# A change to a kernel

A Trainium2 kernel in raw Bass. Each change is traced through the code before it is run; then its result is given, and at the end why.

## The inputs

From the reference program:

~~~python
D_MODEL = 1024
BATCH = 1
SEQ = 512
DEPTH = 4
N_MIXERS = 3
EPS = 1e-6
N_GLA = (DEPTH + 2) // 3
N_SGU = (DEPTH + 1) // 3
N_FOX = DEPTH // 3
GLA_HEADS = 4
GLA_DK = D_MODEL // (2 * GLA_HEADS)
GLA_DV = D_MODEL // GLA_HEADS
GLA_KD = GLA_HEADS * GLA_DK
GLA_VD = GLA_HEADS * GLA_DV
GLA_RANK = 16
GLA_NORMALIZER = 16.0
GLA_CHUNK = 64
GLA_IN = 2 * GLA_KD + 2 * GLA_VD + GLA_RANK
SGU_WIDTH = D_MODEL
SGU_GROUPS = 4
SGU_GDIM = SGU_WIDTH // SGU_GROUPS
SGU_CHUNK = 128
SGU_IN = 3 * SGU_WIDTH
FOX_HEADS = 16
FOX_DH = 64
FOX_AD = FOX_HEADS * FOX_DH
FOX_BLOCK = 128
FOX_IN = 4 * FOX_AD + FOX_HEADS
FORGET_BIAS_INIT = 2.0
DEPTH_2 = 2
N_MIXERS_2 = 2
NEG_INF = -1e30
MIX_WIDTH = D_MODEL
TOK_WIDTH = 3 * MIX_WIDTH // 4
MEM_WIDTH = MIX_WIDTH // 4
DILATED_GROUPS = ((128, 1), (512, 4), (2048, 16))
ATT_HEAD_DIM = 64
ATT_HEADS = TOK_WIDTH // ATT_HEAD_DIM
HEADS_PER_GROUP = ATT_HEADS // len(DILATED_GROUPS)
BAND_BLOCK = 64
REL_BUCKETS = 32
REL_MAX_DIST = 1024
def setup_inputs(seed=0):
    out = dict(first_inputs(seed))
    for name, value in second_inputs(seed + 1).items():
        if name != "x":
            out[name + "_2"] = value
    return out
def setup_inputs(seed=0):
    import zlib
    import numpy as np
    out = dict(_drawn_inputs(seed))
    spreads = {}
    factors = {'fox_b_f': 75.176, 'dn_out_norm_2': 19.72, 'fox_g_q': 3.718, 'fox_g_k': 3.915}
    for name, (base, spread) in spreads.items():
        noise = np.random.default_rng([zlib.crc32(name.encode()), seed]).standard_normal(out[name].shape)
        drawn = base * np.exp(spread * noise) if base else spread * noise
        out[name] = jnp.asarray(drawn.astype(out[name].dtype))
    for name, factor in factors.items():
        out[name] = (out[name] * factor).astype(out[name].dtype)
    return out
~~~

## The kernel

This version passes the check below. Parts that the changes do not touch are left out, as marked.

~~~python
from contextlib import ExitStack
import concourse.bass as bass
from concourse import mybir
F32 = mybir.dt.float32
F32R = mybir.dt.float32r
I8 = mybir.dt.int8
BF16 = mybir.dt.bfloat16
ALU = mybir.AluOpType
ACT = mybir.ActivationFunctionType
AX = mybir.AxisListType.X
P = 128
S = 512
TT = S // P
# ... lines 14 to 21 left out
GH, GDK, GDV = 4, 128, 256
# ... lines 23 to 40 left out
def program(nc, io, out):
    ctx = ExitStack()
    with ctx:
# ... lines 44 to 49 left out
        PS = ctx.enter_context(nc.psum_tensor("PS", [P, 8, 512], F32))
        x = sb("x", [P, TT, D])
        with nc.sbuf_tensor("hT_a", [P, KT, S], F32) as hT_a, nc.sbuf_tensor("hT_b", [P, KT, S], F32) as hT_b:
            pass
        hT_hi = sb("hT_hi", [P, KT, S], F32R)
        hT_lo = sb("hT_lo", [P, KT, S], F32R)
# ... lines 56 to 64 left out
        ident = sb("ident", [P, P])
# ... lines 66 to 80 left out
        w_used = sem("w_used")
# ... lines 82 to 136 left out
        def sp_chunk(n):
            if n >= NS:
                nc.sync.wait_ge(w_used, n - NS + 1)
# ... lines 140 to 150 left out
        def act_feed(upto):
            for n in range(fed.act, min(upto + 1, len(chunks))):
                m = width(n)
                nc.scalar.wait_ge(w_landed[n % NS], landed_at[n])
                if n >= NS:
                    nc.scalar.wait_ge(w_used, n - NS + 1)
                nc.scalar.activation(w_hi[:, n % NS, :, 0:m], w_raw[:, n % NS, :, 0:m], ACT.Copy).then_inc(w_hidone, 1)
            fed.act = max(fed.act, upto + 1)
        def dve_feed(upto):
            for n in range(fed.dve, min(upto + 1, len(chunks))):
                m = width(n)
                nc.vector.wait_ge(w_hidone, n + 1)
                nc.vector.tensor_tensor(w_lo[:, n % NS, :, 0:m], w_raw[:, n % NS, :, 0:m],
                                        w_hi[:, n % NS, :, 0:m].bitcast(F32), ALU.subtract).then_inc(w_lodone, 1)
            fed.dve = max(fed.dve, upto + 1)
        def ahead(b):
            return b.last + NS - 1
# ... lines 168 to 181 left out
        def pe_block(b, forms, a_hi, a_lo, act_ready=None):
            if b.before:
                nc.tensor.wait_ge(ps_evac, b.before.ev)
            for c in range(b.n):
# ... lines 186 to 192 left out
                mm.then_inc(w_used, 1)
# ... lines 194 to 231 left out
        add_vec("b_a", io["gla_b_a"].rearrange("l (r p) -> (l r) p", p=P), 2 * GH)
# ... lines 233 to 272 left out
        def pool_setup():
# ... lines 274 to 281 left out
            then_pool(pool.memset(ident[:], 0.0))
            pool.affine_select(out=ident[:], in_=ident[:], compare_op=ALU.not_equal, fill=1.0, base=0,
                               pattern=[[-1, P]], channel_multiplier=1).then_inc(consts, 1)
            then_pool(pool.memset(lvl[:], 0.0))
            for l, s in enumerate(LEVELS):
# ... lines 287 to 289 left out
                then_pool(pool.affine_select(out=a, in_=a, compare_op=ALU.is_ge, fill=0.0, base=0,
                                             pattern=[[-2 * s, nb], [0, s]], channel_multiplier=1))
                last = pool.affine_select(out=a, in_=a, compare_op=ALU.is_ge, fill=0.0, base=s - 1,
# ... lines 293 to 296 left out
        def pe_setup():
            nc.tensor.wait_ge(consts, 3)
            nc.tensor.wait_ge(vec_landed, 16 * (len(vec_src) + 2))
            nc.tensor.transpose(PS[:, 7, P:P + NCONV], conv_rows, ident[0:NCONV, 0:NCONV])
            nc.tensor.transpose(PS[:, 7, 0:NVEC], vrows[0:NVEC, :], ident[0:NVEC, 0:NVEC]).then_inc(vecT_done, 1)
# ... lines 302 to 307 left out
        def dve_setup():
# ... lines 309 to 311 left out
            nc.vector.tensor_copy(identr[:], ident[0:32, 0:32])
# ... lines 313 to 336 left out
        first = ExitStack()
# ... lines 338 to 397 left out
        def dve_mod(s, lo, hi):
            for i in range(lo, min(hi, KT * len(mod_columns(s)))):
                if i == 0:
                    nc.vector.wait_ge(m_row, mod_rows(s))
                m = mod_columns(s)[i // KT][1]
                acc = macc[:, m * BW:(m + 1) * BW]
                n = (s - 1) * NMC + i
                nc.vector.wait_ge(p_landed[n % MS], 16 * (n // MS + 1))
                nc.vector.scalar_tensor_tensor(out=acc, in0=mraw[:, n % MS, 0, :], scalar=cond[:, i % KT:i % KT + 1], in1=acc,
                                               op0=ALU.mult, op1=ALU.add).then_inc(m_used, 1)
                nc.vector.wait_ge(m_used, n + 1)
        def dve_paced(s, chunk, lo, hi, per):
            for i in range(lo, hi, per):
                dve_feed(chunk + (i - lo) // per)
                dve_mod(s, i, min(i + per, hi))
# ... lines 413 to 468 left out
        def pre_pe(q, banks_free, nt, place):
            for w in banks_free:
                nc.tensor.wait_ge(*w)
            for t in range(nt):
                nc.tensor.wait_ge(q.pre.xnd, q.tb + t + 1)
                for k in range(KT):
                    mm = nc.tensor.transpose(place(k)[:, t * P:(t + 1) * P], q.xn[:, t, k * P:(k + 1) * P], ident[:])
                mm.then_inc(q.pre.tr, 1)
        def trans_pe(cur, nxt, L):
# ... lines 478 to 485 left out
            def out_half(t, h):
                for e, (n, c) in enumerate(cur.ob.win[h]):
# ... lines 488 to 492 left out
                    if t == TT - 1:
                        mm.then_inc(w_used, 1)
                if t < TT - 1 and h:
                    mm.then_inc(trans.out, 1)
            def turn(t):
                t_.wait_ge(trans.xn, n0 + t + 1)
                for k in range(KT):
                    mm = t_.transpose(PS[:, 2 * t + k // 4, (k % 4) * P:(k % 4 + 1) * P], nxt.xn[:, t, k * P:(k + 1) * P], ident[:])
                mm.then_inc(trans.tr, 1)
            if cur:
                early = cur.ob.body[0:4 if cur.mid else 2]
                ready, late = (z.before for z in sorted(cur.ob.half, key=lambda z: z.before.ev))
                for e, (n, h, c) in enumerate(cur.ob.body):
# ... lines 506 to 510 left out
                    if e >= len(early):
                        for t in range(TT):
                            mm = out_pass(n, h, c, t)
                        mm.then_inc(w_used, 1)
# ... lines 515 to 521 left out
                    if e == len(early) - 1:
                        if cur.mid:
                            t_.wait_ge(*cur.g_ready)
                        for n, h, c in early:
                            for t in (0, 1):
                                mm = out_pass(n, h, c, t)
                            mm.then_inc(w_used, 1)
# ... lines 529 to 541 left out
            def unit(u, c0, c1, js=range(4)):
                for c in range(c0, c1):
# ... lines 544 to 558 left out
                    if u == (1 if nxt.halves else TT - 1):
                        mm.then_inc(w_used, 1)
# ... lines 561 to 582 left out
        def trans_act(cur, nxt, L):
            a = nc.scalar
            n0 = TT * L
            def squares(t):
                if t < TT - 1:
                    a.wait_ge(trans.out, (TT - 1) * (L - 1) + t + 1)
                else:
                    a.wait_ge(w_used, cur.ob.last + 1)
# ... lines 591 to 594 left out
            def xsquares(t):
                if cur:
                    a.wait_ge(x_done, n0 - TT + t + 1)
                elif t == 0:
# ... lines 599 to 615 left out
            if not nxt:
                act_feed(cur.ob.last)
# ... lines 618 to 620 left out
            if not cur:
# ... lines 622 to 624 left out
                act_feed(f)
                spread(0)
                act_feed(f + 1)
                spread(1)
                act_bands()
                act_feed(f + 3)
# ... lines 631 to 633 left out
            act_feed(f + 1)
# ... lines 635 to 643 left out
            act_feed(f + 2)
            xsquares(3)
            act_feed(f + 3)
            spread(2)
            spread(3)
        def trans_dve(cur, nxt, L):
# ... lines 650 to 668 left out
            def split(t):
                ts = slice(t * P, (t + 1) * P)
                v.wait_ge(trans.ev, n0 + t + 1)
                th = tmp[:].rearrange("p (k s) -> p k s", s=P)
                then_dve(v.tensor_copy(hT_hi[:, :, ts], th))
                v.tensor_tensor(hT_lo[:, :, ts], th, hT_hi[:, :, ts].bitcast(F32), ALU.subtract).then_inc(trans.sp, 1)
# ... lines 675 to 704 left out
        gla_s = sig("gla", "lowTd wa2 lg lab b_done e ex kq pe_e dg cp kxs kv s o rstd on ot at0 dec qx fm fe szd")
        def gla_layer(i, j):
            q = Group(gla_s)
            q.os, os_at = operand_split, KT * i
# ... lines 709 to 715 stand in the diff
                           b=([P, 2, S],), lowT=([GRANK, S],), wa2=([GRANK, GH * GDK],), z=([P, GH, S],))
            r.lowT, r.wa2 = early.lowT, early.wa2
            q.xn = region(f"gla{j}x", xn=([P, TT, D],)).xn
# ... lines 719 to 721 left out
            V0, Q, K, Z0, V1, Z1 = wb
# ... lines 723 to 727 left out
            NE = 8
            g_small = w.rearrange("(k p) n -> p k n", p=P)[:, :, 6 * BW:6 * BW + GRANK]
            heads = [(h, GH * j + h) for h in range(GH)]
# ... lines 731 to 733 left out
            units = [(Z0, 0), (Z0, 1), (Z0, 2), (Z0, 3), (V1, 0), (V1, 1), (V1, 2), (V1, 3), (Z1, 0), (Z1, 1), (Z1, 2), (Z1, 3)]
            def unit_bank(u):
                return (7, 2, 7)[u % 3]
            def unit_made(u):
                b, n = units[u]
                return (w_used, b.last + 1) if n == 3 else (q.fm, 9 * j + 3 * (u // 4) + n + 1)
# ... lines 740 to 742 left out
            def turned(g):
                return 0 if g % GH == GH - 1 else 3
# ... lines 745 to 755 left out
            def pe():
                pe_ = nc.tensor
                def part(b, forms, c):
                    pe_.wait_ge(w_lodone, b.first + c + 1)
# ... lines 760 to 762 left out
                    mm.then_inc(w_used, 1)
                pe_block(Q, T_forms(Q), hT_hi, hT_lo)
                pe_.wait_ge(ps_evac, V0.ev)
                small_project(2 * j, GRANK)
                k_forms = [T_forms(K)[f] for f in (0, 2, 3, 1)]
                pe_.wait_ge(q.lowTd, j + 1)
                part(K, k_forms, 0)
                pe_.wait_ge(ps_evac, Q.ev)
                pe_.wait_ge(q.wa2, 16 * (j + 1))
                for h, g in heads:
                    pe_.matmul(PS[:, LB[h], :], r.wa2[:, h * GDK:(h + 1) * GDK], r.lowT[:], start=True, stop=True).then_inc(q.lg, 1)
                for c in range(1, K.n):
                    part(K, k_forms, c)
                def finish():
                    pe_.wait_ge(q.szd, KT * (j + 1))
                    pe_mod(i + 1, (2, 3, 1))
                q.mid = finish
                def fill(u, s0, s1):
                    b, n = units[u]
                    bank = unit_bank(u)
                    form = ("tok", bank, natural_tile, n, 0, BW) if b is V1 else ("T", bank, n * P)
                    for s in range(s0, s1):
                        c, k = s // CK, s % CK
                        if k == 0 and n == 0:
                            pe_.wait_ge(w_lodone, b.first + c + 1)
                        mm = form_pass(form, b.first + c, c, k, hT_hi, hT_lo, s == 0, s == KT - 1)
                        if n == 3 and k == CK - 1:
                            mm.then_inc(w_used, 1)
                    if n < 3 and s1 == KT:
                        mm.then_inc(q.fm, 1)
                def turn(g):
                    pe_.wait_ge(q.on, g + 1)
                    if g % GH:
                        pe_.wait_ge(q.szd, 2 * g)
                    for t in range(TT):
# ... lines 798 to 803 stand in the diff
                        pe_.wait_ge(q.kxs, g)
# ... lines 805 to 811 stand in the diff
                        if c >= 2:
                            pe_.wait_ge(q.cp, c - 1)
                        if l:
# ... lines 815 to 821 stand in the diff
                            if h:
# ... lines 823 to 833 stand in the diff
                        if l == 5 and h:
                            turn(g - 1)
                    if g:
                        pe_.wait_ge(q.szd, 2 * g)
                    if h == 2:
                        pe_.wait_ge(*unit_taken(7))
                    for t in range(3):
                        mm = pe_.matmul(PS[:, 3 + t // 2, (t % 2) * GDV:(t % 2 + 1) * GDV], r.KXT[:, t, :],
                                        r.v[:, t, h * GDV:(h + 1) * GDV], start=True, stop=True)
                    mm.then_inc(q.kv, 1)
                    if g:
                        pe_.wait_ge(q.on, g)
                    pe_.wait_ge(q.cp, NE * (g + 1))
                    pe_.wait_ge(q.qx, g + 1)
                    for t in range(TT):
                        o = PS[:, 5 + t // 2, (t % 2) * GDV:(t % 2 + 1) * GDV]
                        mm = pe_.matmul(o, r.AT[:, t, :], r.v[:, t, h * GDV:(h + 1) * GDV], start=True, stop=t == 0)
                        if t:
                            pe_.wait_ge(q.s, 3 * g + t)
                            mm = pe_.matmul(o, r.QX[:, t * P:(t + 1) * P], r.St[:, t - 1, :], start=False, stop=True)
                    mm.then_inc(q.o, 1)
                fill(11, 0, KT)
                turn(heads[-1][1])
                pe_.wait_ge(*unit_taken(11))
            def act():
                a = nc.scalar
                act_feed(ahead(V0))
                a.wait_ge(w_used, V0.last + 1)
                a.activation(r.v[:, :, 0:BW], PS[:, 0:4, :], ACT.Copy).then_inc(ps_evac, 1)
                act_feed(ahead(Q))
                a.wait_ge(w_used, Q.last + 1)
                a.activation(r.qT[:], PS[:, 4:8, :], ACT.Copy, scale=float(GDK) ** -0.5).then_inc(ps_evac, 1)
                act_feed(ahead(Q) + 1)
                if i == 0:
                    a.wait_ge(band_flat, 16)
                for h, g in heads:
                    a.wait_ge(q.lg, g + 1)
                    ins = a.activation(z_[:, h, :], PS[:, LB[h], :], ACT.Abs, bias=vcol("b_a", GH * j + h, 1))
                then_act(ins)
# ... lines 873 to 881 stand in the diff
                    src = PS[:, unit_bank(u), :]
                    if b is V1:
                        ins = a.activation(r.v[:, n, BW:2 * BW], src, ACT.Copy)
                    else:
                        ins = a.activation(r.szT[:, n + (4 if b is Z1 else 0), :], src, ACT.Silu)
# ... lines 887 to 890 left out
                        then_act(a.activation(ajunk[:, 0:GDV], PS[:, 5 + t // 2, (t % 2) * GDV:(t % 2 + 1) * GDV], ACT.Square,
                                              scale=float(GDV) ** -0.5, accum_out=stat[:, 40 + t:41 + t]))
                    a.activation(stat[:, 44:48], stat[:, 40:44], ACT.Sqrt, bias=eps[:]).then_inc(q.rstd, 1)
# ... lines 894 to 909 stand in the diff
                                a.wait_ge(q.kv, g)
                            a.activation(r.KXT[:].rearrange("p t s -> p (t s)"), PS[:, 2, :], ACT.Copy).then_inc(q.kxs, 1)
                        if l == 2:
                            if g:
                                a.wait_ge(q.o, g)
                            if h == 0:
                                a.wait_ge(q.b_done, GH * (j + 1))
                            a.activation(r.dec[:], b_(h).rearrange("p (t s) -> p t s", t=TT)[:, :, P - 1], ACT.Exp,
                                         scale=1 / 16).then_inc(q.dec, 1)
# ... lines 919 to 924 stand in the diff
                act_feed(ob.first + 5)
            def feed_at(h, l):
                return [Z0.first + n for n, at in enumerate([None] * 6 + [(1, 2), (1, 3), (1, 4), (1, 5), (2, 5), (2, 6), (2, 7), (3, 0)])
                        if at == (h, l)]
            def pool():
                p = nc.gpsimd
                pool_mod(i + 1, 28)
                for h, g in heads:
                    p.wait_ge(q.b_done, g + 1)
# ... lines 934 to 947 stand in the diff
                            continue
                        s = LEVELS[l - 1]
                        ev = e.rearrange("p (n z s) -> p n z s", z=2, s=s)
                        bv = b_(h).rearrange("p (n z s) -> p n z s", z=2, s=s)
                        ref = bv[:, :, 0, s - 1:s].to_broadcast([P, S // (2 * s), s])
# ... lines 953 to 957 left out
                        elif h and l < 3:
                            mod_loads(p, i + 1, 25 + 6 * h + l, 26 + 6 * h + l)
            def dve():
                v = nc.vector
# ... lines 962 to 970 stand in the diff
                    then_dve(v.tensor_scalar(b_(h), PS[:, LB[h], :], vcol("b_a", GH * j + h, 1), 0.0, ALU.add, ALU.min))
                    then_dve(v.tensor_tensor(b_(h), b_(h), z_[:, h, :], ALU.subtract))
                    for t in range(TT):
                        ts = slice(t * P, (t + 1) * P)
# ... lines 975 to 982 stand in the diff
                    if g % GH:
                        v.wait_ge(q.ot, g)
                    then_dve(v.reciprocal(stat[:, 52:56], stat[:, 44:48]))
                    for t in range(TT):
                        ins = v.tensor_scalar(r.o[:, t, :], PS[:, 5 + t // 2, (t % 2) * GDV:(t % 2 + 1) * GDV],
                                              stat[:, 52 + t:53 + t], None, ALU.mult)
                    ins.then_inc(q.on, 1)
                def gate(h, g):
                    v.wait_ge(q.ot, g + 1)
                    for f in range(2):
                        k = 2 * h + f
                        v.wait_ge(*szT_taken(k))
# ... lines 995 to 1001 stand in the diff
                        v.tensor_tensor(hT_lo[:, k, :], r.szT[:, k, :], hT_hi[:, k, :].bitcast(F32), ALU.subtract).then_inc(q.os, 1)
                for h, g in heads:
                    def copy_level(l):
                        c = NE * g + l
                        v.wait_ge(*((q.pe_e, c + 1) if l else (q.dg, g + 1)))
                        mask = ident[:].bitcast(mybir.dt.int32) if l == 0 else lvl[:, l - 1, :]
                        if l == 0 and g:
                            v.wait_ge(q.o, g)
                        if c:
                            v.wait_ge(q.cp, c)
                        v.copy_predicated(r.AT[:], mask.unsqueeze(1).to_broadcast([P, TT, P]),
# ... lines 1013 to 1019 stand in the diff
                            continue
                        s = LEVELS[l - 1]
                        ev = e.rearrange("p (n z s) -> p n z s", z=2, s=s)
                        for z, a in ((0, r.kT), (1, r.qT)):
# ... lines 1024 to 1030 stand in the diff
                        for n in feed_at(h, l):
                            dve_feed(n)
                        if l in (1, 2, 3, 5, 7):
                            s = 24 + 6 * h + (1, 2, 3, 5, 7).index(l)
                            dve_mod(i + 1, s, s + 1)
                        if l == 4 and h:
                            normalise(g - 1)
                        if l == 6 and h:
                            gate(h - 1, g - 1)
                    copy_level(NE - 1)
                    v.wait_ge(q.kv, g + 1)
                    for t in range(3):
                        kv = PS[:, 3 + t // 2, (t % 2) * GDV:(t % 2 + 1) * GDV]
                        if t == 0:
                            ins = v.tensor_copy(r.St[:, 0, :], kv)
                        else:
                            ins = v.scalar_tensor_tensor(out=r.St[:, t, :], in0=r.St[:, t - 1, :], scalar=r.dec[:, t:t + 1],
                                                         in1=kv, op0=ALU.mult, op1=ALU.add)
# ... lines 1049 to 1059 stand in the diff
                operand(3)
                dve_feed(ob.first + 5)
                dve_modfin(i + 1, (2, 3, 1))
            return Group(q=q, load=load, pe=pe, act=act, pool=pool, dve=dve)
        def sgu_layer(i, j):
# ... lines 1065 to 1067 left out
            r = region(f"sgu{j}", v=([P, TT, D],), usT=([P, KT, S],), zt=([P, 4, S],), cst=([P, KT, P],),
# ... lines 1069 to 1072 left out
            V0, V1, U0, Z0, U1, Z1 = wb
            for b, last in ((U0, V0), (Z0, U0), (U1, Z0), (Z1, U1)):
                b.half, b.before = 0, last
            ob = add_out(io["sgu_w_out"][j])
            ob.half[0].before, ob.half[1].before = V1, Z1
# ... lines 1078 to 1093 left out
            def pe():
# ... lines 1095 to 1100 left out
                def part(b, c0, c1):
                    for c in range(c0, c1):
# ... lines 1103 to 1106 left out
                        mm.then_inc(w_used, 1)
# ... lines 1108 to 1115 left out
                for g in range(SG):
                    mm = t_.transpose(PS[:, 4, g * P:(g + 1) * P], r.ws[:, g, :], ident[:])
# ... lines 1118 to 1132 left out
                pe_block(Z1, T_forms(Z1), hT_hi, hT_lo)
                t_.wait_ge(q.gated, KT)
            def act():
                a = nc.scalar
                for n, b in enumerate(wb):
                    act_feed(ahead(b))
                    a.wait_ge(w_used, b.last + 1)
# ... lines 1140 to 1142 left out
                    elif b in (U0, U1):
                        f = 0 if b is U0 else 4
                        a.activation(r.usT[:, f:f + 4, :], src, ACT.Gelu_apprx_tanh).then_inc(ps_evac, 1)
                    else:
                        if b is Z1:
# ... lines 1148 to 1152 left out
            def pool():
                def mask():
                    nc.gpsimd.wait_ge(q.ws_in, 16)
                    nc.gpsimd.affine_select(out=r.ws[:], in_=r.ws[:], compare_op=ALU.is_ge, fill=0.0, base=0,
                                            pattern=[[0, SG], [-1, P]], channel_multiplier=1).then_inc(q.ws_masked, 1)
                pool_mod(i + 1, after_two=mask)
            def dve():
# ... lines 1160 to 1188 left out
                dve_mod(i + 1, 25, 27)
# ... lines 1190 to 1209 left out
                dve_paced(i + 1, ahead(Z1) - 3, 41, 47, 2)
                dve_mod(i + 1, 47, 48)
                dve_feed(ahead(Z1))
                v.wait_ge(w_used, Z1.last + 1)
                v.wait_ge(q.us, 1)
                v.wait_ge(q.gated, KT)
                for k in range(KT):
                    u = r.usT[:, k, :]
                    if k >= 4:
                        if k == 4:
                            v.wait_ge(ps_evac, Z1.ev)
# ... lines 1221 to 1227 left out
        su = sig("su", "sc ttr ex scl pt pts pv po")
# ... lines 1229 to 1267 left out
        def fox_layer(i, j):
            q = Group(fox_s)
            q.sc, q.ttr, q.ex, q.scl, q.pt, q.pts, q.pv = su.sc, su.ttr, su.ex, su.scl, su.pt, su.pts, su.pv
# ... lines 1271 to 1275 left out
            r = region(f"fox{j}", qT=([P, KT, S],), kT=([P, KT, S],), v=([P, TT, D],), szT=([P, KT, S],),
                       F=([FH, S],), FR=([P, 3, S],), cm=([P, P],),
# ... lines 1278 to 1288 left out
            V0, Q0, K0, Q1, K1, V1, Z0, Z1 = wb
# ... lines 1290 to 1298 left out
            decay_rows = nc.dram_tensor("decay_rows", (FH, S), F32, kind="Internal").ap()
            def row_load(h):
                nc.sync.dma_start(r.FR[:, h % 3, :], bass.AP(decay_rows.tensor, h * S, [[0, P], [1, S]])).then_inc(FR_in[h % 3], 16)
# ... lines 1302 to 1326 left out
            def pe():
                t_ = nc.tensor
                def part(b, c0, c1):
                    if c0 == 0 and b.before:
                        t_.wait_ge(ps_evac, b.before.ev)
                    for c in range(c0, c1):
                        t_.wait_ge(w_lodone, b.first + c + 1)
                        for form in T_forms(b) if b in (Z0, Z1) else tok_forms(b):
                            for k in range(CK):
                                mm = form_pass(form, b.first + c, c, k, hT_hi, hT_lo, c == 0 and k == 0, c == b.n - 1 and k == CK - 1)
                        mm.then_inc(w_used, 1)
                def upright(x):
                    t_.wait_ge(lens.nrm, TT * x + TT)
                    s = bank_set(normed[x])
                    for t in range(TT):
                        for c in range(4):
                            mm = t_.transpose(PS[:, s + c, t * P:(t + 1) * P], tok(x)[:, t, c * P:(c + 1) * P], ident[:])
# ... lines 1344 to 1354 left out
                part(Z1, 0, 4)
# ... lines 1356 to 1360 left out
                def scores(u):
# ... lines 1362 to 1368 left out
                    t_.matmul(o, (hT_a if h % 2 else r.qT)[:, h // 2, t * P:n], r.kT[:, h // 2, 0:n], start=True, stop=False)
                    t_.matmul(PS[:, u % 3, t * P:n], r.unit[:], r.mask[:], start=False, stop=True).then_inc(q.sc, 1)
                def turn(u):
# ... lines 1372 to 1375 left out
                    for k in range(t + 1):
                        mm = t_.transpose(PS[:, 3 + u % 2, k * P:(k + 1) * P], pb(u)[:, k * P:(k + 1) * P], ident[:])
# ... lines 1378 to 1389 left out
                for u in range(len(units) + 2):
                    if u + 1 < len(units):
                        scores(u + 1)
                    if u == 1:
                        t_.wait_ge(ps_evac, Z1.ev)
# ... lines 1395 to 1399 left out
            def act():
                a = nc.scalar
                def decays():
# ... lines 1403 to 1408 left out
                    then_act(a.activation(z, z, ACT.Exp, scale=-1.0))
# ... lines 1410 to 1418 left out
                for n, b in zip(kinds, wb):
                    if b is Q0:
                        act_feed(ahead(b) - 2)
                        decays()
                    act_feed(ahead(b))
                    a.wait_ge(w_used, b.last + 1)
                    s = bank_set(b)
                    src = PS[:, s:s + 4, :]
                    if b in normed:
                        x = normed.index(b)
                        lengths(x, s)
                        act_feed(ahead(b) + 2)
                        a.wait_ge(lens.sum, x + 1)
                        a.activation((r.qT, r.kT)[x % 2][:, 4 * (x // 2):4 * (x // 2) + 4, :], src, ACT.Identity,
                                     scale=r.gains[:, x % 2:x % 2 + 1]).then_inc(ps_evac, 1)
                    elif n < 6:
# ... lines 1435 to 1444 left out
                for u, (h, t) in enumerate(units):
                    a.wait_ge(q.ttr, u + 1)
                    p = pb(u)[:, 0:(t + 1) * P]
                    a.activation(p, p, ACT.Exp, scale=-1.0, bias=r.st[:, u % 3, 0:1], accum_out=r.st[:, u % 3, 1:2]).then_inc(q.ex, 1)
# ... lines 1449 to 1451 left out
            def pool():
# ... lines 1453 to 1456 left out
                p.affine_select(out=r.cm[:], in_=r.cm[:], compare_op=ALU.is_ge, fill=NEG, base=0,
# ... lines 1458 to 1460 left out
                p.wait_ge(w_used, Z1.last + 1)
                for k in range(NP):
                    then_pool(p.tensor_copy(hT_a[64:P, k, :], r.qT[64:P, k, :]))
                    p.memset(r.qT[64:P, k, :], 0.0).then_inc(q.pad, 1)
# ... lines 1465 to 1467 left out
            def dve():
# ... lines 1469 to 1491 left out
                for m, b in enumerate(wb):
# ... lines 1493 to 1500 left out
                    dve_mod(i + 1, KT * m, KT * m + KT)
                v.wait_ge(q.cm, 1)
                v.tensor_copy(r.unit[:], ident[:])
                v.tensor_copy(r.mask[:], r.cm[:]).then_inc(q.cmb, 1)
                def scale(u):
                    h, t = units[u]
                    v.wait_ge(q.ex, u + 1)
# ... lines 1508 to 1548 left out
        def softmax_units(units, u0, s0, p0, buf):
# ... lines 1550 to 1553 left out
            def pe(gate, late=None, between=None):
# ... lines 1555 to 1559 left out
                def turn(w):
                    t_.wait_ge(*((su.scl, w.norm_n) if w.norm else (su.ex, w.u + 1)))
                    if w.u >= 2:
                        t_.wait_ge(su.pts, w.u - 1)
                    for k in range(w.n // P):
                        mm = t_.transpose(PS[:, 3 + w.u % 2, k * P:(k + 1) * P], Pb[:, w.u % 3, k * P:(k + 1) * P], ident[:])
# ... lines 1566 to 1589 left out
            def act(out_view, between=None):
# ... lines 1591 to 1600 left out
                for u, w in enumerate(units):
                    a.wait_ge(su.ttr, w.u + 1)
                    p = Pb[:, w.u % 3, 0:w.n]
                    a.activation(p, p, ACT.Exp, scale=-1.0, bias=w.nm, accum_out=w.den).then_inc(su.ex, 1)
# ... lines 1605 to 1614 left out
            def dve(between=None):
                v = nc.vector
                def scale(w):
                    if not w.norm:
                        return
                    v.wait_ge(su.ex, w.u + 1)
# ... lines 1621 to 1648 left out
        def att_layer(l):
# ... lines 1650 to 1653 left out
            r = region("att", qk=([P, 12, S],), v=([P, TT, 3 * AHG * 64],), qm=([P, 2, S],), mk=([P, 2, ML],),
                       mv=([P, 2, ML],), B0=([P, AHG, 3 * P],), B1=([P, AHG, P],), B2=([P, AHG, P],), zero=([P, ML],),
                       oT=([P, KT, S],), P=([P, 3, 3 * P],), PT=([P, 2, 3 * P],), nd=([P, 2, AH, TT],), W=([P, TT, AH],), own=([P, TT],),
# ... lines 1657 to 1719 left out
            def pe():
                t_ = nc.tensor
                def part(b, forms, c0, c1):
                    if c0 == 0 and b.before:
                        t_.wait_ge(ps_evac, b.before.ev)
                    for c in range(c0, c1):
# ... lines 1726 to 1729 left out
                        mm.then_inc(w_used, 1)
# ... lines 1731 to 1745 left out
                def weight_rows(n):
# ... lines 1747 to 1750 left out
                    for c in range(2):
                        for t in range(TT):
                            mm = t_.matmul(PS[64 * c:64 * c + 64, 7, t * P:(t + 1) * P],
                                           r.W[:, t, 2 * n + c:2 * n + c + 1].to_broadcast([P, 64]), ident[:], start=True, stop=True)
# ... lines 1755 to 1764 left out
            def act():
# ... lines 1766 to 1773 left out
                def block_done(b):
                    act_feed(ahead(b))
                    a.wait_ge(w_used, b.last + 1)
# ... lines 1777 to 1782 left out
                act_feed(ahead(qk1) - 2)
# ... lines 1784 to 1806 left out
                def between(u):
                    if u == NU + 2:
                        a.wait_ge(q.e1, 1)
                        a.activation(r.Ex, r.Ex, ACT.Exp, scale=-1.0).then_inc(q.e2, 1)
# ... lines 1811 to 1822 left out
            def dve():
                v = nc.vector
                dve_feed(ahead(qk0))
                v.tensor_reduce(out=r.own[:], in_=ident[:].rearrange("p (j t) -> p t j", t=TT), op=ALU.add, axis=AX)
# ... lines 1827 to 1831 left out
                v.tensor_copy(hf[:, 1, :].rearrange("p (c r) -> p c r", r=4), ident[:].unsqueeze(2).to_broadcast([P, P, 4]))
# ... lines 1833 to 1879 left out
        def ffn_layer(l, m):
# ... lines 1881 to 1883 left out
            r = region(f"ffn{m}", hi=([P, FT, S], F32R), lo=([P, FT, S], F32R), sg=([P, 2, S],))
# ... lines 1885 to 1899 left out
            def act():
                a = nc.scalar
                for n, b in enumerate(wb):
                    act_feed(ahead(b))
                    a.wait_ge(w_used, b.last + 1)
# ... lines 1905 to 1935 left out
        scr_t = nc.dram_tensor("dn_t", (2 * NH, P, S), F32, kind="Internal").ap()
        def dn_layer(l):
# ... lines 1938 to 1944 left out
            q.xm, q.pc, q.xe, q.te, q.tm, q.ym = su.sc, su.ttr, su.ex, su.pts, su.pt, su.pv
# ... lines 1946 to 1953 left out
            r, m_, a_, d_ = overlays(
                "dn", dict(qkvT=([P, 3 * HP, S],), szT=([P, HP, S],), oT=([P, 2, S],), low=([P, TT, 24],),
# ... lines 1956 to 1958 left out
                dict(hi=([P, KT, ML], F32R), lo=([P, KT, ML], F32R), raw=([P, 4, S],), qm=([P, 2, S],), qmo=([P, 2, S],),
                     mk=([P, 2, ML],), mv=([P, 2, ML],), zero=([P, 2, ML],)),
                dict(N=([P, NA, 2, S],), two=([P, 2, S],), P=([P, 3, ML],)),
                dict(keep=([P, NA, 2, S],), U=([P, 2, S],), v=([P, 2, S],), TT=([P, 2, S],), AT=([P, 2, 2, S],),
                     Tm=([P, S],)))
# ... lines 1964 to 2067 left out
            def solved_out(e, g):
                for k in range(2 * GN[g]):
                    for c in range(TT):
                        p0 = 16 * k + 4 * c
                        dst = bass.AP(scr_t.tensor, (2 * NA * g + k) * P * S + c * P, [[32 * S + 32, 4], [S, 32], [1, 32]])
# ... lines 2073 to 2087 left out
            def lower(e, g):
                return e.affine_select(out=sub[g].W, in_=sub[g].W, compare_op=ALU.is_ge, fill=0.0, base=0,
# ... lines 2090 to 2094 left out
            def pe():
                t_ = nc.tensor
                def part(b, forms, c0, c1, a_hi=hT_hi, a_lo=hT_lo, ready=None):
                    if c0 == 0 and b.before:
                        t_.wait_ge(ps_evac, b.before.ev)
                    for c in range(c0, c1):
# ... lines 2101 to 2106 left out
                        mm.then_inc(w_used, 1)
                def chunk_matrix(h, banks):
# ... lines 2109 to 2115 left out
                    for c in range(TT):
                        t_.matmul(PS[:, b1_, cs(c)], r.g[:, c, NH + k:NH + k + 1].to_broadcast([P, P]), r.ntri[:], start=True, stop=False)
                        mm = t_.matmul(PS[:, b1_, cs(c)], r.lnb[:, c, NH + k:NH + k + 1].to_broadcast([P, P]), ident[:],
# ... lines 2119 to 2136 left out
                def upright(n):
                    for c in range(TT):
                        mm = t_.transpose(PS[:, 7, cs(c)], r.qkvT[:, n, cs(c)], ident[:])
# ... lines 2140 to 2170 left out
                def turn(h, n):
                    for d in range(2 if n < 2 else 1):
# ... lines 2173 to 2182 left out
                        for c in range(TT):
                            mm = t_.transpose(PS[:, 2 + d, cs(c)], Tm(h, d)[:, cs(c)], ident[:])
                        mm.then_inc(q.tm, 1)
                def recur(h, c, hop):
                    k = HO[h]
                    for d in range(2):
# ... lines 2189 to 2199 left out
                        elif hop == 1:
                            if c:
                                t_.wait_ge(q.rr, B.rr + j + 1)
                            elif d == 0:
# ... lines 2204 to 2210 left out
                        else:
                            if c == 0 and d == 0:
                                if h:
                                    t_.wait_ge(q.oy, B.oy + 3 * h - 2)
                                t_.matmul(PS[:, 6, :], r.zr[0:1, :], r.zr[0:1, 0:1].to_broadcast([1, S]), start=True, stop=False)
# ... lines 2216 to 2230 left out
                def length_rows(h):
                    t_.wait_ge(q.oy, B.oy + 3 * h + 2)
                    for c in range(TT):
                        mm = t_.matmul(PS[:, 7, cs(c)], stat[:, 44 + c:45 + c].to_broadcast([P, P]), ident[:], start=True, stop=True)
# ... lines 2235 to 2348 left out
            def act():
                a = nc.scalar
                def raw_out(b, n):
                    a.wait_ge(w_used, b.last + 1)
# ... lines 2353 to 2367 left out
                def decay_exp(h):
                    for d in range(2):
                        a.wait_ge(q.nd, B.nd + 2 * h + d + 1)
                        a.activation(Nt(h, d), Nt(h, d), ACT.Exp).then_inc(q.nx, 1)
# ... lines 2372 to 2386 left out
                a.wait_ge(w_used, zb.last + 1)
# ... lines 2388 to 2406 left out
                a.wait_ge(w_used, kv.last + 1)
# ... lines 2408 to 2416 left out
                a.activation(r.beta[:], r.lnb[:], ACT.Exp).then_inc(q.gact, 1)
# ... lines 2418 to 2429 left out
                a.wait_ge(w_used, qm.last + 1)
# ... lines 2431 to 2439 left out
                for h in range(NH + 1):
                    inv, rec = h < NH, h > 0
                    p = h % 2
                    def rows_exp(d):
# ... lines 2444 to 2446 left out
                        a.activation(ajunk[:] if d == 0 else qg_at(h), PS[:, 2 + d, :], ACT.Exp).then_inc(q.eg, 1)
# ... lines 2448 to 2478 left out
                    if inv:
                        turned_out(h, 1)
                        for d in range(2):
                            D_ = d_.AT[:, p, d, :]
                            a.activation(D_, D_, ACT.Exp).then_inc(q.Dx, 1)
# ... lines 2484 to 2497 left out
            def pool():
# ... lines 2499 to 2504 left out
                p.dma_start(bass.AP(scr_t.tensor, 0, [[S, P], [P * S, 2 * NH], [1, S]]),
                            m_.zero[:].rearrange("p a s -> p (a s)").unsqueeze(1).to_broadcast([P, 2 * NH, S])).then_inc(q.wout, 16)
# ... lines 2507 to 2860 left out
~~~

## The check

Each version is built for the chip and then run in the instruction-level simulator with its race detector on. The run must end, and the outputs must be finite and agree with the reference within bounds. A version can fail by a data race, a semaphore race, a deadlock, NaN or inf, wrong values, a read of memory that it has not written, or a refusal by the build. The simulator fills memory that was never written with NaN and refuses most reads of bytes that still belong to an earlier tile. The race detector takes semaphore waits and drains, with what follows from them, as order. Queue order serves between TensorE's matmuls and transposes, except in the row-tile case below; on another engine it does not order a compute instruction's write after an earlier compute instruction's read, whatever the distance. It also counts as data races, when nothing orders them, two engines on one PSUM bank and 32-partition quadrant, reads included; two matmuls from different row tiles of one tiling mode into one bank and quadrant; and two Pool instructions in which different Q7 cores both read or both write the same 16 partitions, the cores being counted from each operand's start partition. A wait on an engine's compute instruction covers its earlier compute instructions. Most reads of SBUF or PSUM bytes last written under another tensor's name are refused, padding included.

## Change 1, to the kernel above

~~~diff
--- before.py
+++ after.py
@@ -709,7 +709,7 @@
             norm_front(q, i)
             q.st = stat
             r = region(f"gla{j}", qT=([P, GH, S],), kT=([P, GH, S],), v=([P, TT, D],), szT=([P, KT, S],),
-                       b=([P, GH, S],), E=([P, 2, S],),
+                       b=([P, GH, S],), E=([P, 3, S],),
                        AT=([P, TT, P],), QX=([P, S],), KXT=([P, TT, P],), St=([P, 3, GDV],), o=([P, TT, GDV],),
                        dec=([P, TT],))
             early = region(f"gla{j}e", qT=([P, GH, S],), kT=([P, GH, S],), v=([P, TT, D],), szT=([P, KT, S],),
@@ -798,6 +798,8 @@
                         for f in range(2):
                             mm = pe_.transpose(PS[:, turned(g) + f, t * P:(t + 1) * P], r.o[:, t, f * P:(f + 1) * P], ident[:])
                     mm.then_inc(q.ot, 1)
+                pe_.wait_ge(q.b_done, GH * j + 1)
+                fill(0, 0, 3)
                 for h, g in heads:
                     pe_.wait_ge(q.kq, NE * g + 1)
                     if g:
@@ -805,7 +807,7 @@
                     if h:
                         pe_.wait_ge(*unit_taken(3 * h - 2))
                     for t in range(TT):
-                        mm = pe_.transpose(PS[:, 2, t * P:(t + 1) * P], r.E[:, 0, t * P:(t + 1) * P], ident[:])
+                        mm = pe_.transpose(PS[:, 2, t * P:(t + 1) * P], r.E[:, NE * g % 3, t * P:(t + 1) * P], ident[:])
                     mm.then_inc(q.pe_e, 1)
                     for l in range(NE):
                         c = NE * g + l
@@ -815,7 +817,7 @@
                             pe_.wait_ge(q.kq, c + 1)
                         for t in range(TT):
                             ts = slice(t * P, (t + 1) * P)
-                            a, m = (r.kT[:, h, ts], r.qT[:, h, ts]) if l == 0 else (r.E[:, c % 2, ts], r.E[:, c % 2, ts])
+                            a, m = (r.kT[:, h, ts], r.qT[:, h, ts]) if l == 0 else (r.E[:, c % 3, ts], r.E[:, c % 3, ts])
                             mm = pe_.matmul(PS[:, l % 2, ts], a, m, start=True, stop=True)
                         mm.then_inc(q.pe_e if l else q.dg, 1)
                         if l == 0:
@@ -823,11 +825,13 @@
                                 pe_.wait_ge(*unit_taken(3 * h - 1))
                             else:
                                 pe_.wait_ge(q.b_done, GH * (j + 1))
-                        if l == 3:
+                        if l == (3 if h else 2):
                             pe_.wait_ge(q.kxs, g + 1)
-                        if l == 6:
+                        if l == (6 if h else 5):
                             pe_.wait_ge(*unit_taken(3 * h))
-                        if h < GH - 1:
+                        if h == 0:
+                            fill(*((0, 3, 6), (0, 6, 8), (1, 0, 3), (1, 3, 5), (1, 5, 8), (2, 0, 3), (2, 3, 6), (2, 6, 8))[l])
+                        elif h < GH - 1:
                             fill(3 * h + (0, 0, 0, 1, 1, 1, 2, 2)[l], *((0, 3), (3, 6), (6, 8), (0, 3), (3, 6), (6, 8), (0, 4), (4, 8))[l])
                         else:
                             fill(3 * h + l // 4, 2 * (l % 4), 2 * (l % 4) + 2)
@@ -873,9 +877,12 @@
                 then_act(a.activation(z_, z_, ACT.Exp, scale=-1.0))
                 a.activation(z_, z_, ACT.Ln, bias=1.0).then_inc(q.lab, 1)
                 act_feed(ahead(K))
+                def decay_exp(c):
+                    a.wait_ge(q.e, c + 1)
+                    a.activation(r.E[:, c % 3, :], r.E[:, c % 3, :], ACT.Exp, scale=1 / 16).then_inc(q.ex, 1)
+                decay_exp(NE * GH * j)
                 a.wait_ge(w_used, K.last + 1)
                 a.activation(r.kT[:], PS[:, 0:4, :], ACT.Copy).then_inc(ps_evac, 1)
-                act_feed(ahead(K) + 1)
                 def take(u):
                     b, n = units[u]
                     a.wait_ge(*unit_made(u))
@@ -894,16 +901,14 @@
                 for h, g in heads:
                     for l in range(NE):
                         c = NE * g + l
-                        a.wait_ge(q.e, c + 1)
-                        a.activation(r.E[:, c % 2, :], r.E[:, c % 2, :], ACT.Exp, scale=1 / 16).then_inc(q.ex, 1)
+                        if h or l:
+                            decay_exp(c)
                         if l == 0 and h:
                             take(3 * h - 1)
-                        if l == 5:
+                        if l == (5 if h else 4):
                             take(3 * h)
                         if l == 7:
                             take(3 * h + 1)
-                        for n in feed_at(h, l):
-                            act_feed(n)
                         if l == 1:
                             a.wait_ge(q.pe_e, NE * g + 1)
                             if g:
@@ -919,6 +924,10 @@
                             a.activation(r.QX[:], b_(h), ACT.Exp, scale=1 / 16).then_inc(q.dec, 1)
                         if l == 3 and h:
                             squares(g - 1)
+                        if h == 0 and l == 1:
+                            act_feed(ahead(K) + 1)
+                        for n in feed_at(h, l):
+                            act_feed(n)
                 squares(heads[-1][1])
                 act_feed(ob.first + 3)
                 take(11)
@@ -934,14 +943,14 @@
                     bt = b_(h).rearrange("p (t s) -> p t s", t=TT)
                     for l in range(NE):
                         c = NE * g + l
-                        if c >= 2:
-                            p.wait_ge(q.pe_e, c - 1)
-                        if h == 0 and l == 1:
-                            p.wait_ge(q.e, NE * g + 1)
-                            p.wait_ge(q.b_done, g + 3)
+                        if c >= 3:
+                            p.wait_ge(q.pe_e, c - 2)
+                        if h == 0 and l in (1, 2):
+                            p.wait_ge(q.b_done, g + 1 + l)
+                        if h == 0 and l == 3:
+                            p.wait_ge(q.b_done, g + 4)
                             p.memset(r.AT[:], 0.0).then_inc(q.at0, 1)
-                            p.wait_ge(q.at0, j + 1)
-                        e = r.E[:, c % 2, :]
+                        e = r.E[:, c % 3, :]
                         if l == 0:
                             p.tensor_tensor(e.rearrange("p (t s) -> p t s", t=TT),
                                             bt[:, :, P - 1:P].to_broadcast([P, TT, P]), bt, ALU.subtract).then_inc(q.e, 1)
@@ -962,9 +971,9 @@
                 small_dve(2 * j, GRANK)
                 dve_paced(i + 1, V0.last + 1, 0, 20, 3)
                 dve_feed(ahead(Q))
-                dve_mod(i + 1, 20, 24)
                 v.wait_ge(small.mm, 2 * j + 1)
                 v.tensor_copy(r.lowT[:], PS[0:GRANK, 1, :]).then_inc(q.lowTd, 1)
+                dve_mod(i + 1, 20, 24)
                 dve_feed(ahead(Q) + 1)
                 v.wait_ge(q.lab, j + 1)
                 for h, g in heads:
@@ -975,8 +984,6 @@
                         ins = v.tensor_tensor_scan(b_(h)[:, ts], ones[:], b_(h)[:, ts], 0.0, ALU.mult, ALU.add)
                     ins.then_inc(q.b_done, 1)
                 dve_feed(ahead(K))
-                dve_feed(ahead(K) + 1)
-                v.wait_ge(q.at0, j + 1)
                 v.wait_ge(ps_evac, K.ev)
                 def normalise(g):
                     v.wait_ge(q.rstd, g + 1)
@@ -995,7 +1002,7 @@
                         v.scalar_tensor_tensor(out=r.szT[:, k, :], in0=PS[:, turned(g) + f, :], scalar=vcol("g_head", KT * j + k, 1),
                                                in1=r.szT[:, k, :], op0=ALU.mult, op1=ALU.mult).then_inc(q.szd, 1)
                 def operand(h):
-                    v.wait_ge(w_used, Z1.last + 1)
+                    v.wait_ge(w_used, Z1.first + h + 1)
                     v.wait_ge(q.szd, KT * j + 2 * h + 2)
                     for k in (2 * h, 2 * h + 1):
                         then_dve(v.tensor_copy(hT_hi[:, k, :], r.szT[:, k, :]))
@@ -1013,7 +1020,7 @@
                                           PS[:, l % 2, :].rearrange("p (t s) -> p t s", t=TT)).then_inc(q.cp, 1)
                     for l in range(NE):
                         c = NE * g + l
-                        e = r.E[:, c % 2, :]
+                        e = r.E[:, c % 3, :]
                         v.wait_ge(q.ex, c + 1)
                         if l == 0:
                             v.tensor_tensor(e, e, r.kT[:, h, :], ALU.mult).then_inc(q.kq, 1)
@@ -1024,7 +1031,11 @@
                             ins = v.tensor_tensor(ev[:, :, z, :], ev[:, :, z, :],
                                                   a[:, h, :].rearrange("p (n z s) -> p n z s", z=2, s=s)[:, :, z, :], ALU.mult)
                         ins.then_inc(q.kq, 1)
+                        if h == 0 and l == 1:
+                            v.wait_ge(q.at0, j + 1)
                         copy_level(l - 1)
+                        if h == 0 and l == 1:
+                            dve_feed(ahead(K) + 1)
                         if l == 3:
                             v.wait_ge(q.dec, 2 * g + 2)
                             v.tensor_tensor(r.QX[:], r.QX[:], r.qT[:, h, :], ALU.mult).then_inc(q.qx, 1)
@@ -1049,11 +1060,11 @@
                         ins.then_inc(q.s, 1)
                         v.wait_ge(q.s, 3 * g + t + 1)
                     dve_mod(i + 1, 29 + 6 * h, 30 + 6 * h)
-                normalise(heads[-1][1])
                 dve_feed(ob.first + 1)
                 operand(0)
+                normalise(heads[-1][1])
+                operand(1)
                 dve_feed(ob.first + 2)
-                operand(1)
                 gate(*heads[-1])
                 dve_feed(ob.first + 3)
                 operand(2)
~~~

### Trace

1. Hunks in order.
 - `E=([P, 2, S],)` becomes `[P, 3, S]`: AT, QX, KXT, St, o and dec move 2 KiB up in the gla region.
 - PE: a new `wait_ge(q.b_done, GH * j + 1)` and `fill(0, 0, 3)` (bank 7) come before the heads. E is indexed by `c % 3`. For h = 0 the fills, the kxs wait and the unit wait come earlier.
 - ACT: `decay_exp(c)` uses `c % 3`. Its first call stands before K's evacuation. `take(0)` moves to l = 4 and the feeds move later.
 - Pool: `pe_e` waits are for c - 2. For h = 0 the b_done waits are g + 1 + l at l = 1, 2 and g + 4 at l = 3, where AT's memset now stands.
 - DVE: lowT is copied before `dve_mod(20, 24)`. The at0 wait and one feed move to h = 0, l = 1. `operand` waits for `Z1.first + h + 1`. The tail is reordered.

2. Is the ring of three E slots protected in steady state? Pool fills slot c % 3 after `pe_e >= c - 2`. Each head gives eight pe_e: the transpose, then l = 1..7. The matmul of step c - 3 with l > 0 gives value c - 2, and for l = 0 the transpose gives it. Trip c = 3 waits for 1, the transpose of slot 0. Trip c = 10 waits for 8, the l = 7 matmul of head 0. Trip c = 31 waits for 29, the matmul of c = 28. The last reader is covered each time, and DVE's writes precede it through kq. Reuse of the ring is ordered.

3. Can the earlier fills deadlock? PE at h = 0, l = 1 runs `fill(0, 6, 8)`, which may need `w_lodone` up to Z0's fourth chunk. DVE feeds `ahead(K) + 1` at l = 1 after `copy_level(0)`, which needs dg and at0. Pool gives at0 at l = 3 after b_done g + 4 and pe_e >= 1 for j = 0, and PE gave that pe_e just after kq 1. ACT feeds at l = 1 after pe_e 1. That chunk needs K's last w_used, already given. No cycle appears. `fill(0, 0, 3)` needs only Z0's first chunks, which `ahead(K)` covers if NS is large enough; NS is left out.

4. Do units and banks agree in head 0? Unit 0 (bank 7) finishes at l = 1 and ACT takes it at l = 4. PE waits for it at l = 5 before unit 2 starts bank 7. Unit 1 (bank 2) starts at l = 2, after `q.kxs`, finishes at l = 4 and is taken at l = 7. The slices (0,3),(3,6),(6,8) / (0,3),(3,5),(5,8) / (0,3),(3,6),(6,8) cover eight passes per unit. The first fill of bank 7 waits for b_done of head 0 only, so it is safe if `LB[0]` is 7; LB is left out and nothing rests on it.

5. May `operand(h)` write hT_hi earlier? It overwrites k = 2h, 2h + 1. Unit 11, the last reader, increments w_used once per chunk of CK passes. With four chunks of two, `Z1.first + h + 1` is the count after chunk h. The szd waits for heads 0 and 1 are already met before `normalise` of head 3. The feed to `ob.first + 1` has its ACT side at (3, 0), since Z0.first + 13 is that chunk. That tail holds.

6. What lies under E? The second view, `early`, has the same qT, kT, v and szT, then `b=([P, 2, S],)` 4 KiB, lowT 2 KiB, wa2 2 KiB and z 8 KiB. The main view has b 8 KiB, then E. Both z and E therefore start 8 KiB after szT. Formerly z[0], z[1] lay on E0, E1, z[2] on AT and z[3] on QX. Now z[0], z[1], z[2] lie on E0, E1, E2 and z[3] on AT. The line defining `z_` is left out, but the old waits (b_done g + 3 before AT's memset, GH * (j + 1) before QX) fit this overlay exactly.

7. Who still reads z when Pool starts? DVE reads `z_[:, h, :]` in `tensor_tensor(b_(h), b_(h), z_[:, h, :], ALU.subtract)` and then gives b_done g + 1 for head h. Layer j = 0: c = 0 writes slot 0 after b_done 1 (z[0] read). c = 1 writes slot 1 after b_done 2. c = 2 writes slot 2 after b_done 3. AT is set after b_done 4. Every write follows its reader.

8. Does the same hold for j = 1? N_GLA is (4 + 2) // 3 = 2, so there is a second GLA layer. There g = 4 and c = 8 * 4 = 32 at l = 0. With two slots 32 % 2 was 0, but 32 % 3 is 2. Pool executes `p.wait_ge(q.b_done, g + 1)`, that is 5, then pe_e >= 30, long met by layer 0's total of 32, and writes E[:, 2, :], which is z[2].
 DVE gives b_done 5 after head 0 and reads z[2] only in head 2, before b_done 7. The waits `g + 1 + l` stand at l = 1, 2, after this write. Nothing printed orders Pool's first write after DVE's read of z[2].

9. Could another wait cover it? ACT's `decay_exp(NE * GH * j)` waits only for `q.e`, so it too rewrites slot 2 early. PE's wait is for b_done 5 and lies downstream. At l = 1 slot 0 waits for b_done 6 and at l = 2 slot 1 for 7, both ample. Only c = 32 is open. Its consequence would also be a wrong b for head 2, if the write lands before the read.

10. Weighing: the handover from z to E is correct only where NE * GH * j is a multiple of 3. In the second GLA layer Pool's tensor_tensor and ACT's Exp write z[2]'s bytes while DVE's read of them is unordered. The detector should report this on any schedule, before output values are compared. No deadlock or build refusal was found ahead of it; the growth is 2 KiB and the total cannot be formed. The forecast is a data race.

Verdict before the run: it fails with a data race (chance of passing: 6 in 100).

### Result

The version read memory that it had not written, or went out of bounds.

~~~text
RuntimeError: Attempt to read data for sbuf tensor gla1e_z (id: 104) accessed memory that's potentially conflicting with
  - gla1_E (line 343, 
~~~

## Trying a fix

Step 8 found it: the message, cut after "line 343, ", has DVE's read of `gla1e_z` meeting `gla1_E`, the second layer's slot 2 at c = 32. The repair counts slots within the layer, `NE * h + l`, at all five uses; semaphore counts stay global.

~~~diff
--- before.py
+++ after.py
@@ -808,5 +808,5 @@
                         pe_.wait_ge(*unit_taken(3 * h - 2))
                     for t in range(TT):
-                        mm = pe_.transpose(PS[:, 2, t * P:(t + 1) * P], r.E[:, NE * g % 3, t * P:(t + 1) * P], ident[:])
+                        mm = pe_.transpose(PS[:, 2, t * P:(t + 1) * P], r.E[:, NE * h % 3, t * P:(t + 1) * P], ident[:])
                     mm.then_inc(q.pe_e, 1)
                     for l in range(NE):
@@ -818,5 +818,5 @@
                         for t in range(TT):
                             ts = slice(t * P, (t + 1) * P)
-                            a, m = (r.kT[:, h, ts], r.qT[:, h, ts]) if l == 0 else (r.E[:, c % 3, ts], r.E[:, c % 3, ts])
+                            a, m = (r.kT[:, h, ts], r.qT[:, h, ts]) if l == 0 else (r.E[:, (NE * h + l) % 3, ts], r.E[:, (NE * h + l) % 3, ts])
                             mm = pe_.matmul(PS[:, l % 2, ts], a, m, start=True, stop=True)
                         mm.then_inc(q.pe_e if l else q.dg, 1)
@@ -880,5 +880,6 @@
                 def decay_exp(c):
                     a.wait_ge(q.e, c + 1)
-                    a.activation(r.E[:, c % 3, :], r.E[:, c % 3, :], ACT.Exp, scale=1 / 16).then_inc(q.ex, 1)
+                    slot = (c - NE * GH * j) % 3
+                    a.activation(r.E[:, slot, :], r.E[:, slot, :], ACT.Exp, scale=1 / 16).then_inc(q.ex, 1)
                 decay_exp(NE * GH * j)
                 a.wait_ge(w_used, K.last + 1)
@@ -951,5 +952,5 @@
                             p.wait_ge(q.b_done, g + 4)
                             p.memset(r.AT[:], 0.0).then_inc(q.at0, 1)
-                        e = r.E[:, c % 3, :]
+                        e = r.E[:, (NE * h + l) % 3, :]
                         if l == 0:
                             p.tensor_tensor(e.rearrange("p (t s) -> p t s", t=TT),
@@ -1021,5 +1022,5 @@
                     for l in range(NE):
                         c = NE * g + l
-                        e = r.E[:, c % 3, :]
+                        e = r.E[:, (NE * h + l) % 3, :]
                         v.wait_ge(q.ex, c + 1)
                         if l == 0:
~~~

Each GLA layer now starts at slot 0, so Pool's first three writes follow b_done g + 1, g + 2 and g + 3, the reads of z[0], z[1] and z[2]. Reuse stays three steps apart, so `pe_e >= c - 2` still names the last reader: c = 35 waits for 33, the transpose of c = 32. No space or semaphore count changes. The risk left is a fault hidden later, in `LB`, `NS` or the overlays left out. Chance of passing: 80 in 100.

The patched version passed the check.

The pass confirms that the second GLA layer was the fault's place; the patched version was not run on a chip. The patch cures the fault: the slot numbers change and no wait is added, so the three-slot ring and the earlier fills stay. The cause's "DVE's read" and slot are inferred: the message prints neither. It does show that `gla1e_z` and `gla1_E` share bytes; that `z_` is that tensor, and which slot lies under which head, rest on left-out lines. No printed use of the global index is left over.

## Why change 1 failed

The rule is that a slot over bytes still in use may be written only behind the wait that frees those bytes, in each layer. Before the change the global counter met it because 4 * 8 = 32 is even: with two slots, the second layer began at slot 0 again, and Pool's b_done waits matched the reads of z. Three slots do not divide 32.

A chip could be harmed too. The Trainium skill's architecture page says engines run in parallel and synchronize only through semaphores, so head 2 could subtract decay data in place of z.

The trace in hindsight. Steps 8 and 9 reached the cause. Step 10 went wrong: "The detector should report this on any schedule, before output values are compared." It assumed that an unordered pair is reported as a race first, without following which access comes first. DVE has a `v.tensor_scalar`, a subtraction and four scans for head 1, and then head 2's `v.tensor_scalar(b_(h), ...)`, between b_done 5 and its read of z[2]. Once past `pool_mod(i + 1, 28)`, whose waits are left out, Pool needs only b_done 5, its pe_e wait being met. So its write likely precedes the read, and the check's sentence "Most reads of SBUF or PSUM bytes last written under another tensor's name are refused, padding included" makes that likely a failed read. E and z carry different names, which step 6 had itself laid out.

Whether the race detector would also object was not shown. Step 9 left the consequence as "a wrong b for head 2" and never applied the name rule. Step 3 left the value of NS open for `fill(0, 0, 3)`, but its "No cycle appears" rests on NS for the later fills of unit 0 too, and should have said so. Step 4 calls the first fill safe "if `LB[0]` is 7" and then says that nothing rests on it; the safety of that fill does. The patched version's pass shows that neither left-out value made the check fail.

To carry over. When a ring over an overlay changes depth, recompute the first slot of every layer from the running counter and match it with the wait that frees those bytes. If the late reader uses another tensor name and the early write likely lands first, a refused read may come rather than a race report.
